# A change to a kernel

A Trainium2 kernel in raw Bass. Each change is traced through the code before it is run; then its result is given, and at the end why.

## The inputs

From the reference program:

~~~python
D_MODEL = 1024
BATCH = 1
SEQ = 512
DEPTH = 2
CHUNK = 64
Q_BLOCK = 128
N_HEADS = 8
QK_NOPE_DIM = 128
QK_ROPE_DIM = 64
V_HEAD_DIM = 128
Q_LORA_RANK = 512
KV_LORA_RANK = 256
ROPE_THETA = 10000.0
MAX_POS_OFFSET = 16384
CONV_WIDTH = 3
D_FF = ((8 * D_MODEL // 3 + 255) // 256) * 256
RMS_EPS = 1e-6
N_MLA_LAYERS = (DEPTH + 1) // 2
N_CONV_LAYERS = DEPTH // 2
MLA_IN_DIM = Q_LORA_RANK + KV_LORA_RANK + QK_ROPE_DIM
kernel_name = "hybrid_mla_shortconv_swiglu_trunk"
_drawn_inputs = setup_inputs
def setup_inputs(seed: int = 0) -> dict:
    key = jax.random.key(seed)
    ks = jax.random.split(key, 24)
    def w(k, shape, fan_in):
        return jax.random.normal(k, shape, jnp.float32) * (fan_in ** -0.5)
    def gain(k, shape):
        return 1.0 + 0.05 * jax.random.normal(k, shape, jnp.float32)
    x = jax.random.normal(ks[0], (BATCH, SEQ, D_MODEL), jnp.float32)
    offset = jax.random.randint(ks[1], (BATCH, 1), 0, MAX_POS_OFFSET, dtype=jnp.int32)
    positions = (offset + jnp.arange(SEQ, dtype=jnp.int32)[None, :]).astype(jnp.int32)
    L_a, L_b = N_MLA_LAYERS, N_CONV_LAYERS
    return {
        "x": x,
        "positions": positions,
        "mla_norm": gain(ks[2], (L_a, D_MODEL)),
        "mla_w_in": w(ks[3], (L_a, D_MODEL, MLA_IN_DIM), D_MODEL),
        "mla_g_cq": gain(ks[4], (L_a, Q_LORA_RANK)),
        "mla_g_ckv": gain(ks[5], (L_a, KV_LORA_RANK)),
        "mla_w_uq": w(ks[6], (L_a, Q_LORA_RANK, N_HEADS * (QK_NOPE_DIM + QK_ROPE_DIM)), Q_LORA_RANK),
        "mla_w_ukv": w(ks[7], (L_a, KV_LORA_RANK, N_HEADS * (QK_NOPE_DIM + V_HEAD_DIM)), KV_LORA_RANK),
        "mla_w_o": w(ks[8], (L_a, N_HEADS * V_HEAD_DIM, D_MODEL), N_HEADS * V_HEAD_DIM),
        "conv_norm": gain(ks[9], (L_b, D_MODEL)),
        "conv_w_in": w(ks[10], (L_b, D_MODEL, 3 * D_MODEL), D_MODEL),
        "conv_w": w(ks[11], (L_b, CONV_WIDTH, D_MODEL), CONV_WIDTH),
        "conv_w_out": w(ks[12], (L_b, D_MODEL, D_MODEL), D_MODEL),
        "ffn_norm": gain(ks[13], (DEPTH, D_MODEL)),
        "ffn_w_gate": w(ks[14], (DEPTH, D_MODEL, D_FF), D_MODEL),
        "ffn_w_up": w(ks[15], (DEPTH, D_MODEL, D_FF), D_MODEL),
        "ffn_w_down": w(ks[16], (DEPTH, D_FF, D_MODEL), D_FF),
        "final_norm": gain(ks[17], (D_MODEL,)),
    }
def setup_inputs(seed=0):
    import zlib
    import numpy as np
    out = dict(_drawn_inputs(seed))
    spreads = {}
    factors = {'mla_norm': 3.256,
     'mla_g_cq': 5.611,
     'mla_g_ckv': 3.639,
     'ffn_norm': 3.196,
     'conv_norm': 4.398}
    for name, (base, spread) in spreads.items():
        noise = np.random.default_rng([zlib.crc32(name.encode()), seed]).standard_normal(out[name].shape)
        drawn = base * np.exp(spread * noise) if base else spread * noise
        out[name] = __import__('jax').numpy.asarray(drawn.astype(out[name].dtype))
    for name, factor in factors.items():
        out[name] = (out[name] * factor).astype(out[name].dtype)
    return out
~~~

## The kernel

This version passes the check below. Parts that the changes do not touch are left out, as marked.

~~~python
from collections import Counter
from contextlib import ExitStack, contextmanager
import math
import numpy as np
import concourse.bass as bass
from concourse import mybir
F32 = mybir.dt.float32
F32R = mybir.dt.float32r
I32 = mybir.dt.int32
ALU = mybir.AluOpType
ACT = mybir.ActivationFunctionType
AX_X = mybir.AxisListType.X
ds = bass.ds
P = 128
SEQ = 512
TOK = SEQ // P
D = 1024
KD = D // P
HEADS, NOPE, ROPE, VDIM = 8, 128, 64, 128
QRANK, KVRANK = 512, 256
KQ, KKV = QRANK // P, KVRANK // P
D_FF = (8 * D // 3 + 255) // 256 * 256
KF = D_FF // P
CONV = 3
EPS = 1e-6
SCALE = 1.0 / math.sqrt(NOPE + ROPE)
HALF = ROPE // 2
SLOT = KD * 2 * P
PAIRS = HEADS // 2
DOWN_K = [range(0, 8), range(8, 16), range(16, KF)]
UQ_N = KQ * 2 * (NOPE + ROPE)
UKV_N = KKV * 2 * (NOPE + VDIM)
KR_N = KD * 2 * ROPE
# ... lines 34 to 44 left out
QN, QR = 0, 2 * SEQ
KN = QR + SEQ
VV = KN + 2 * SEQ
PT = [VV + TOK * 2 * VDIM, VV + TOK * 2 * VDIM + TOK * PT_STEP + P]
OO = PT[1] + TOK * PT_STEP + P
CKV = OO + (HEADS - KKV) * SEQ
MASK_Q = OO + HEADS * SEQ
MASK_K = MASK_Q + P
# ... lines 53 to 62 stand in the diff
def two_pi_parts():
    rest, parts = 2 * math.pi, []
    for _ in range(2):
        exponent = math.floor(math.log2(rest))
# ... lines 67 to 70 left out
class Tally:
    def __init__(self):
        self.base, self.here, self.per, self.i = Counter(), Counter(), {}, None
    def add(self, name, k=1):
        self.here[name] += k
        return self.now(name)
    def now(self, name):
        n = self.base[name] + self.here[name]
        per = self.per.get(name, 0)
        return n if self.i is None or not per else self.i * per + n
    @contextmanager
    def loop(self, engine, rounds, **per):
        self.base, self.here = self.base + self.here, Counter()
        with engine.Fori(0, rounds) as i:
            self.per, self.i = per, i
            yield i
            assert dict(+self.here) == per, (dict(self.here), per)
        self.base += Counter({k: v * rounds for k, v in per.items()})
        self.here, self.per, self.i = Counter(), {}, None
# ... lines 90 to 93 left out
    c0 = PT[h] + qi * P
    return t[:, c0:c0 + TOK * PT_STEP].rearrange("p (j c) -> p j c", j=TOK)[:, 0:qi + 1, 0:P]
def build(nc, x, xt, positions, vectors, weights_in, out):
    with ExitStack() as ctx:
        def sb(name, cols, dt=F32):
            return ctx.enter_context(nc.sbuf_tensor(name, [P, cols], dt))
        def sem(name):
            return ctx.enter_context(nc.semaphore(name))
        xT = sb("xT", KD * SEQ)
        a_hi, a_lo = sb("a_hi", KD * SEQ, F32R), sb("a_lo", KD * SEQ, F32R)
        mid_hi, mid_lo = sb("mid_hi", KF * SEQ, F32R), sb("mid_lo", KF * SEQ, F32R)
        raw = [sb(f"raw{s}", SLOT) for s in range(2)]
        w_hi = [sb(f"w_hi{s}", SLOT, F32R) for s in range(2)]
        w_lo = [sb(f"w_lo{s}", SLOT, F32R) for s in range(2)]
        work = sb("work", 6 * SEQ)
        cos, sin = sb("cos", SEQ), sb("sin", SEQ)
        rstd = sb("rstd", SEQ)
        acc = sb("acc", SEQ)
        sq = sb("sq", SEQ)
        ident, ones = sb("ident", P), sb("ones", P)
# ... lines 114 to 120 stand in the diff
        A, MID = (a_hi, a_lo), (mid_hi, mid_lo)
        LATENT = tuple(t[:, CKV:CKV + KKV * SEQ] for t in MID)
# ... lines 123 to 133 stand in the diff
        def tap(t, m):
            return vec[:, VEC["conv_w"] + t * KD + m:VEC["conv_w"] + t * KD + m + 1]
        def turned_bank(h, qi):
            return bank[TURNED[h][qi]][:, 0:(qi + 1) * P].rearrange("p (j c) -> p j c", c=P)
        x_loaded = [sem(f"x_loaded{m}") for m in range(KD)]
        positions_loaded, vectors_loaded = sem("positions_loaded"), sem("vectors_loaded")
        raw_loaded = [sem(f"raw_loaded{s}") for s in range(2)]
# ... lines 141 to 151 stand in the diff
        hi_taken = sem("hi_taken")
        squared = sem("squared")
        taps_started = sem("taps_started")
# ... lines 155 to 161 stand in the diff
        token_scales = sem("token_scales")
        tile_summed = sem("tile_summed")
        rms_spread = sem("rms_spread")
        rms_done = sem("rms_done")
        silu_done = sem("silu_done")
        angles_ready, trig_done = sem("angles_ready"), sem("trig_done")
        masks_made, ones_made, ident_made = sem("masks_made"), sem("ones_made"), sem("ident_made")
        keys_done = sem("keys_done")
        rope_ready = sem("rope_ready")
# ... lines 171 to 184 left out
        def _(sp):
            T = Tally()
            def load_x(m):
                sp.dma_start(tile(xT, m), xt[m * P:(m + 1) * P, :]).then_inc(x_loaded[m], 16)
            def load(s, c, n=SLOT):
                wait(sp, w_split[s], T.add(f"slot{s}") - 1)
                sp.dma_start(raw[s][:, 0:n].rearrange("p (o n) -> p o n", o=1),
                             weights_in[ds(c, 1), :, 0:n].rearrange("o p n -> p o n")).then_inc(raw_loaded[s], 16)
            def loads(c0, rounds, sizes):
                per = len(sizes)
                with T.loop(sp, rounds, slot0=per // 2, slot1=per // 2) as i:
                    for k, n in enumerate(sizes):
# ... lines 197 to 221 stand in the diff
            for layer in range(2):
                c = loads(c, KF // 2, [SLOT] * 2)
                c = loads(c, 2, DOWN_N * 2)
                if layer == 0:
                    c = loads(c, 8, [SLOT] * 2)
            for m in range(KD):
                sp.wait_ge(y_ready, m + 1)
                sp.dma_start(out[m * P:(m + 1) * P, :], tile(xT, m)).then_inc(out_stored, 16)
# ... lines 230 to 235 stand in the diff
                instruction.then_inc(own, 1)
                n[0] += 1
                pool.wait_ge(own, n[0])
# ... lines 239 to 256 stand in the diff
            T = Tally()
# ... lines 258 to 265 stand in the diff
        def _(pe):
            T = Tally()
            def open_bank(b):
                wait(pe, drained[b], T.add(f"b{b}") - 1)
            def taken(b):
                pe.wait_ge(drained[b], T.now(f"b{b}"))
# ... lines 272 to 275 left out
            def slot(s, c0):
# ... lines 277 to 279 left out
            def chunk(s, banks, buf, ks=range(KD), first=True, last=True, ready=None, n0=0):
                pe.wait_ge(w_split[s], T.add(f"slot{s}"))
                if first:
                    for b in banks:
                        open_bank(b)
                k_tiles(s, banks, buf, ks, first, last, ready, n0).then_inc(chunk_done[s], 1)
            def k_tiles(s, banks, buf, ks, first, last, ready=None, n0=0):
                for n, k in enumerate(ks):
                    if ready is not None:
                        pe.wait_ge(operand_ready, ready + k + 1)
                    for m, b in enumerate(banks):
                        mm = product(bank[b][:, :], slot(s, ((n0 + n) * len(banks) + m) * P), operand(buf, k),
                                     first and n == 0, last and n == len(ks) - 1)
                return mm
            def stat(b, tiles):
                if tiles:
# ... lines 296 to 305 stand in the diff
                for j in range(TOK):
                    pe.wait_ge(token_scales, T.add("scales"))
                    mm = pe.matmul(bank[b][:, j * P:(j + 1) * P], ones[:, :], diagonals[:, j * P:(j + 1) * P], start=True, stop=True)
                mm.then_inc(rms_spread, 1)
# ... lines 310 to 336 stand in the diff
                open_bank(b)
                for k in range(KKV):
# ... lines 339 to 350 stand in the diff
                if m == 0:
                    mm.then_inc(first_query_done, 1)
                if m == 1:
                    mm.then_inc(chunk_done[s], 1)
            def values(s):
                for j in range(TOK):
# ... lines 357 to 359 left out
                    for k in range(KKV):
                        c = tuple(t[:, k * SEQ + j * P:k * SEQ + (j + 1) * P] for t in LATENT)
                        wv = tuple(t[:, (k * 4 + 2) * P:(k * 4 + 4) * P] for t in (w_hi[s], w_lo[s]))
                        mm = product(bank[b][:, j % 2 * 2 * VDIM:(j % 2 + 1) * 2 * VDIM], c, wv, k == 0, k == KKV - 1)
# ... lines 364 to 375 stand in the diff
                        o = bank[qi][:, 0:L]
                        qn = tuple(t[:, QN + h * SEQ + qi * P:QN + h * SEQ + (qi + 1) * P] for t in MID)
                        qr = MID[h][:, QR + qi * P:QR + (qi + 1) * P]
# ... lines 379 to 393 left out
            def heads(turned, values_taken):
                for b, n in values_taken:
                    pe.wait_ge(drained[b], n)
                for h, o in enumerate(HEAD_BANKS):
                    for b, n in turned[h]:
                        pe.wait_ge(drained[b], n)
                    open_bank(o)
                    for j in range(TOK):
                        v0, p0, n = VV + (j * 2 + h) * VDIM, PT[h] + j * SEQ, SEQ - j * P
                        mm = product(bank[o][:, j * P:], tuple(t[:, v0:v0 + VDIM] for t in MID),
                                     tuple(t[:, p0:p0 + n] for t in MID), j == 0, j == TOK - 1)
                    mm.then_inc(head_done, 1)
# ... lines 406 to 421 stand in the diff
            taken(4)
            taken(5)
            with T.loop(pe, PAIRS - 1, slot0=1, slot1=1, rope=1, probs=8, **ROUND_USES):
                values_taken = [(b, T.now(f"b{b}")) for b in V_BANKS]
                scores()
                pe.wait_ge(w_split[0], T.add("slot0"))
# ... lines 428 to 471 left out
            def ffn(made):
# ... lines 473 to 479 left out
                with T.loop(pe, 2, slot0=3, slot1=3, b4=1, b5=1, b6=1, b7=1):
                    for c in range(6):
# ... lines 482 to 484 left out
                        else:
                            pe.wait_ge(w_split[c % 2], T.add(f"slot{c % 2}"))
                            for m, b in enumerate(banks):
                                for n, k in enumerate(ks):
                                    if c < 3 and m == 0:
                                        pe.wait_ge(operand_ready, made + k + 1)
                                    mm = product(bank[b][:, :], slot(c % 2, (n * 2 + m) * P), operand(MID, k), False, k == KF - 1)
                                mm.then_inc((tile_summed, chunk_done[c % 2])[m], 1)
                return made + KF
            made = ffn(made)
# ... lines 495 to 499 left out
            with T.loop(pe, 2, slot0=1, slot1=1, b0=1, b1=1, b2=1, b3=1):
                for s in range(2):
                    chunk(s, CONV_OUT_BANKS[s], MID, ready=made)
# ... lines 503 to 509 stand in the diff
            T = Tally()
            def split(s, n=SLOT):
                k = T.add(f"slot{s}")
                act.wait_ge(raw_loaded[s], (k - 1) * 16)
                act.wait_ge(chunk_done[s], k - 1)
                act.activation(w_hi[s][:, 0:n], raw[s][:, 0:n], ACT.Copy).then_inc(hi_split[s], 1)
            def rms(b, width):
                act.wait_ge(stat_summed, T.add("stat"))
                act.activation(bank[b][:, :], bank[b][:, :], ACT.Sqrt, bias=eps[:, 0:1], scale=1.0 / width).then_inc(rms_done, 1)
            def token_rms_of(b, width):
                act.wait_ge(stat_summed, T.add("stat"))
                act.activation(token_rms[:, :], bank[b][:, 0:TOK], ACT.Sqrt, bias=eps[:, 0:1], scale=1.0 / width).then_inc(drained[b], 1)
            def take(dst, src, scale=1.0):
                act.activation(dst, src, ACT.Copy, scale=scale).then_inc(hi_taken, 1)
            def square(src, dst, ring):
                if ring:
                    wait(act, squares_added, max(0, T.add("added") - ring))
                act.activation(dst, src, ACT.Square).then_inc(squared, 1)
            def banks_used(uses):
                for b, n in uses.items():
                    T.add(b, n)
            def square_drained(b, src, dst, ring):
                act.wait_ge(drained[b], T.add(f"b{b}"))
                square(src, dst, ring)
            def take_x(ms):
                for m in ms:
                    act.wait_ge(x_loaded[m], 16)
                    take(tile(a_hi, m), tile(xT, m), gain("mla_norm", m))
# ... lines 538 to 590 stand in the diff
                    take(tile(mid_hi[:, KN:], h), bank[b][:, :])
            def queries(s):
                for h in range(2):
                    if h == 0:
                        act.wait_ge(first_query_done, T.add("query"))
                    else:
                        act.wait_ge(chunk_done[s], T.now(f"slot{s}"))
                    take(tile(mid_hi[:, QN:], h), bank[Q_BANKS[h]][:, :])
            def values(s):
                act.wait_ge(chunk_done[s], T.now(f"slot{s}"))
                for h, b in enumerate(V_BANKS):
                    take(tile(mid_hi[:, VV:], h), bank[b][:, :])
            def exps(h):
                for qi in range(TOK):
                    act.wait_ge(max_ready, T.add("max"))
                    k, L = h * TOK + qi, (qi + 1) * P
                    act.activation(work[:, PROB[h][qi]:PROB[h][qi] + L], bank[qi][:, 0:L], ACT.Exp, bias=exp_bias[:, k:k + 1],
                                   scale=query_scale[:, qi:qi + 1], accum_out=row_sum[:, k:k + 1]).then_inc(drained[qi], 1)
            def normalised(h):
                for qi in range(TOK):
                    act.wait_ge(inverse_ready, T.add("inverse"))
                    k, pr = h * TOK + qi, work[:, PROB[h][qi]:PROB[h][qi] + (qi + 1) * P]
                    act.activation(pr, pr, ACT.Copy, scale=row_inv[:, k:k + 1]).then_inc(probs_ready, 1)
# ... lines 614 to 617 left out
            def rotary_queries():
                act.wait_ge(rotated, T.add("rotated"))
                for h in range(2):
# ... lines 621 to 627 stand in the diff
            for h in range(2):
                act.activation(tile(a_lo, KQ + KKV + h), tile(work, 2), ACT.Copy,
# ... lines 630 to 637 stand in the diff
                split(1, UKV_N)
                exps(1)
                normalised(1)
# ... lines 641 to 697 left out
        def _(v):
            T = Tally()
            def do(instruction):
                instruction.then_inc(step, 1)
                T.add("step")
            def settle():
                v.wait_ge(step, T.now("step"))
            def drain(b, instruction):
                instruction.then_inc(drained[b], 1)
                T.add(f"b{b}")
            def ready(instruction):
                instruction.then_inc(operand_ready, 1)
                T.add("operand")
            def all_ready():
                v.wait_ge(operand_ready, T.now("operand"))
# ... lines 713 to 715 left out
            def done(s):
                v.wait_ge(chunk_done[s], T.now(f"slot{s}"))
            def split(s, n=SLOT):
                v.wait_ge(hi_split[s], T.add(f"slot{s}") - 1)
                v.tensor_tensor(w_lo[s][:, 0:n], raw[s][:, 0:n], w_hi[s][:, 0:n], ALU.subtract).then_inc(w_split[s], 1)
# ... lines 721 to 733 left out
            def add_squares(buffers):
                for buf in buffers:
                    wait(v, squares_added, T.now("added"))
                    v.wait_ge(squared, T.add("squared"))
                    T.add("added")
                    v.tensor_tensor(acc[:, :], acc[:, :], buf, ALU.add).then_inc(squares_added, 1)
# ... lines 740 to 743 left out
            def scaled(m, b):
                drain(b, v.tensor_tensor(tile(work, m), bank[b][:, :], rstd[:, :], ALU.mult))
            def taken():
                v.wait_ge(hi_taken, T.add("taken"))
            def lo(dst, src, hi):
                return v.tensor_tensor(dst, src, hi, ALU.subtract)
            def rotate(dst, tmp, src, b=None):
                do(v.tensor_tensor(dst, src, cos[:, :], ALU.mult))
                for to, of in SWAPPED:
                    part = v.tensor_tensor(tmp[to, :], src[of, :], sin[of, :], ALU.mult)
                    if to.start and b is not None:
                        drain(b, part)
                        landed(b)
                    else:
                        do(part)
# ... lines 759 to 769 stand in the diff
            v.memset(mask_q[:, 0:P // 2], 1.0)
            v.memset(mask_q[:, P // 2:P], 0.0)
            v.memset(mask_k[:, 0:P // 2], 0.0)
            v.memset(mask_k[:, P // 2:P], MASKED).then_inc(masks_made, 1)
            def first_split(i):
                v.wait_ge(piece_hi, i + 1)
                v.tensor_tensor(piece(w_lo, i), piece(raw, i), piece(w_hi, i), ALU.subtract).then_inc(piece_split[i], 1)
            def x_rest(ms):
                for m in ms:
# ... lines 779 to 794 stand in the diff
            def less_turns(unit):
                do(v.tensor_scalar(turns, angle, 1.0 / (2 * math.pi * unit), ROUND, ALU.mult, ALU.add))
                settle()
# ... lines 798 to 802 left out
            v.wait_ge(positions_loaded, 16)
            do(v.tensor_copy(angle, turns.bitcast(I32)))
            settle()
# ... lines 806 to 851 stand in the diff
                    drain(b, lo(tile(mid_lo[:, KN:], h), bank[b][:, :], tile(mid_hi[:, KN:], h)))
            def queries():
                for h in range(2):
                    b = Q_BANKS[h]
                    taken()
                    drain(b, lo(tile(mid_lo[:, QN:], h), bank[b][:, :], tile(mid_hi[:, QN:], h)))
            def rotate_queries():
                v.wait_ge(rotary_done, T.add("rope"))
                rotate(tile(work, 5), sq[:, :], bank[Q_BANKS[2]][:, :], b=Q_BANKS[2])
            def rotary_queries():
# ... lines 862 to 866 left out
                for h in range(2):
                    for half in (0, ROPE):
                        own_dims, other = (slice(half + g * HALF, half + (g + 1) * HALF) for g in (h, 1 - h))
                        ins = v.tensor_copy(tile(MID[h][:, QR:], 0)[other, :], rest[own_dims, :])
                ins.then_inc(rope_ready, 1)
            def values():
                for h, b in enumerate(V_BANKS):
                    taken()
                    drain(b, lo(tile(mid_lo[:, VV:], h), bank[b][:, :], tile(mid_hi[:, VV:], h)))
# ... lines 876 to 883 left out
            def inverse_sums(h):
                for qi in range(TOK):
                    k = h * TOK + qi
                    v.wait_ge(drained[qi], T.add(f"b{qi}"))
                    v.reciprocal(row_inv[:, k:k + 1], row_sum[:, k:k + 1]).then_inc(inverse_ready, 1)
            def turned(h, tiles):
                for qi in tiles:
                    taken()
                    drain(TURNED[h][qi], lo(turned_view(mid_lo, h, qi), turned_bank(h, qi), turned_view(mid_hi, h, qi)))
            def heads(o):
                for h, b in enumerate(HEAD_BANKS):
                    v.wait_ge(head_done, T.add("heads"))
                    do(v.tensor_copy(HEAD_OUT[0][:, ds(o + h * SEQ, SEQ)], bank[b][:, :]))
                settle()
# ... lines 898 to 919 stand in the diff
                inverse_sums(0)
                row_maxima(1)
                inverse_sums(1)
                turned(0, range(TOK))
                v.wait_ge(rope_ready, T.now("rope"))
# ... lines 925 to 1018 left out
            for c in range(12):
# ... lines 1020 to 1048 left out
                    do(v.tensor_tensor(B[b], B[b], y[b], ALU.mult))
                settle()
                inner_operands(m, 0)
                split(c % 2)
# ... lines 1053 to 1059 stand in the diff
def columns(w, cols):
    return w.reshape(-1, P, w.shape[1])[:, :, cols].transpose(1, 0, 2).reshape(P, -1)
def weight_stream(w):
    def span(c0, n=2 * P):
# ... lines 1064 to 1073 stand in the diff
    latents = [pair(ukv, h, ((0, NOPE), (NOPE, VDIM))) for h in range(0, HEADS, 2)]
    yield from (latents[0], queries[0])
    for q, kv in zip(queries[1:], latents[1:]):
        yield from (q, kv)
# ... lines 1078 to 1098 left out
    for c, chunk in enumerate(chunks):
# ... lines 1100 to 1120 left out
~~~

## The check

Each version is built for the chip and then run in the instruction-level simulator with its race detector on. The run must end, and the outputs must be finite and agree with the reference within bounds. A version can fail by a data race, a semaphore race, a deadlock, NaN or inf, wrong values, a read of memory that it has not written, or a refusal by the build. The simulator fills memory that was never written with NaN and refuses most reads of bytes that still belong to an earlier tile.

## Change 1, to the kernel above

~~~diff
--- before.py
+++ after.py
@@ -53,10 +53,11 @@
 assert MASK_K + P <= KF * SEQ
 PI_BELOW = 3.1415925
 ROUND = 1.5 * 2.0 ** 23
-FIRST_PIECES = ((0, 0, 1), (0, 1, 4), (0, 4, KD), (1, 0, 4), (1, 4, KD))
+FIRST_PIECES = ((0, 0, 256), (0, 256, 1024), (0, 1024, 2048), (1, 0, KR_N))
 WARM_UP = 17
 MASKED = -float(2.0 ** 93)
 Q_BANKS, K_BANKS, V_BANKS, TURNED, HEAD_BANKS = (4, 5, 6), (1, 2), (4, 5), ((7, 0, 7, 0), (7, 0, 6, 0)), (3, 7)
+LATENT_BANKS, KEY_BANK, CQ_BANKS = (4, 5), 6, (1, 2, 0, 3)
 W_O_BANKS, DOWN_BANKS, CONV_OUT_BANKS = ((4, 5), (2, 6)), ((4, 5), (6, 7)), ((0, 1), (2, 3))
 ROUND_USES = dict(b0=6, b1=3, b2=3, b3=3, b4=2, b5=2, b6=2, b7=4)
 PROB = [[h * 1280 + x for x in (0, 128, 384, 768)] for h in range(2)]
@@ -114,7 +115,11 @@
         vec = sb("vec", N_COLS)
         row_max, exp_bias, row_sum, row_inv = (sb(n, 8) for n in ("row_max", "exp_bias", "row_sum", "row_inv"))
         token_rms = sb("token_rms", TOK)
-        token_sum = sb("token_sum", TOK + 1)
+        token_sum = sb("token_sum", TOK)
+        x_scale, x_scale2, latent_sum, latent_rms, latent_scale = (
+            sb(n, TOK) for n in ("x_scale", "x_scale2", "latent_sum", "latent_rms", "latent_scale"))
+        query_sum = sb("query_sum", TOK)
+        act_scratch = sb("act_scratch", 1)
         query_scale = sb("query_scale", TOK)
         eps = sb("eps", 1)
         bank = [ctx.enter_context(nc.psum_tensor(f"bank{b}", [P, SEQ], F32)) for b in range(8)]
@@ -123,11 +128,11 @@
         HEAD_OUT = tuple(t[:, OO:OO + HEADS * SEQ] for t in MID)
         def tile(t, m, n=SEQ):
             return t[:, m * SEQ:m * SEQ + n]
-        x_tokens = [(work[:, j * D:(j + 1) * D], j, slice(0, D)) for j in range(TOK - 1)]
-        x_tokens += [(acc[:, :], TOK - 1, slice(0, SEQ)), (sq[:, :], TOK - 1, slice(SEQ, D))]
+        x_tokens = [work[:, j % 3 * D:(j % 3 + 1) * D] for j in range(TOK)]
+        query_squares = [acc[:, :], sq[:, :], sq[:, :], rstd[:, :]]
         def piece(t, i):
-            s, k0, k1 = FIRST_PIECES[i]
-            return t[s][:, k0 * 2 * P:k1 * 2 * P]
+            s, c0, c1 = FIRST_PIECES[i]
+            return t[s][:, c0:c1]
         def gain(name, m):
             return vec[:, ds(m + VEC[name], 1)] if not isinstance(m, int) else vec[:, VEC[name] + m:VEC[name] + m + 1]
         SWAPPED = ((slice(0, ROPE), slice(ROPE, P)), (slice(ROPE, P), slice(0, ROPE)))
@@ -141,11 +146,12 @@
         piece_loaded = [sem(f"piece_loaded{i}") for i in range(len(FIRST_PIECES))]
         piece_hi = sem("piece_hi")
         piece_split = [sem(f"piece_split{i}") for i in range(len(FIRST_PIECES))]
-        tokens_loaded = [sem(f"tokens_loaded{i}") for i in range(TOK + 1)]
-        tokens_squared, tokens_summed = sem("tokens_squared"), sem("tokens_summed")
+        tokens_loaded = [sem(f"tokens_loaded{j}") for j in range(TOK)]
+        tokens_squared = sem("tokens_squared")
+        latent_squared, latent_added = sem("latent_squared"), sem("latent_added")
         hi_split = [sem(f"hi_split{s}") for s in range(2)]
         w_split = [sem(f"w_split{s}") for s in range(2)]
-        piece_split[2], piece_split[4] = w_split
+        piece_split[2], piece_split[3] = w_split
         chunk_done = [sem(f"chunk_done{s}") for s in range(2)]
         drained = [sem(f"drained{b}") for b in range(8)]
         operand_ready = sem("operand_ready")
@@ -155,7 +161,6 @@
         query_squares_added = sem("query_squares_added")
         squares_added = sem("squares_added")
         stat_summed = sem("stat_summed")
-        latent_scaled = sem("latent_scaled")
         key_rotated = sem("key_rotated")
         key_rest, key_ready = sem("key_rest"), sem("key_ready")
         rotated = sem("rotated")
@@ -197,25 +202,27 @@
                         load(k % 2, i * per + (c0 + k), n)
                 return c0 + rounds * per
             def load_piece(i):
-                sl, k0, k1 = FIRST_PIECES[i]
-                sp.dma_start(piece(raw, i), weights_in[sl, :, k0 * 2 * P:k1 * 2 * P]).then_inc(piece_loaded[i], 16)
+                sl, c0, c1 = FIRST_PIECES[i]
+                sp.dma_start(piece(raw, i), weights_in[sl, :, c0:c1]).then_inc(piece_loaded[i], 16)
+            load_piece(0)
             load_x(0)
             sp.dma_start(vec[:, :], vectors).then_inc(vectors_loaded, 16)
-            load_piece(0)
+            load_piece(1)
             load_x(1)
-            load_piece(1)
             load_x(2)
             load_x(3)
             load_piece(2)
             for m in range(4, KD):
                 load_x(m)
             load_piece(3)
-            load_piece(4)
-            for i, (to, j, cols) in enumerate(x_tokens):
-                sp.dma_start(to, x[j * P:(j + 1) * P, cols]).then_inc(tokens_loaded[i], 16)
             T.add("slot0")
             T.add("slot1")
-            for c, n in [(2, SLOT), (3, KR_N), (4, UKV_N), (5, UQ_N)]:
+            load(0, 2)
+            for j in range(TOK):
+                if j == 3:
+                    sp.wait_ge(tokens_squared, 1)
+                sp.dma_start(x_tokens[j], x[j * P:(j + 1) * P, :]).then_inc(tokens_loaded[j], 16)
+            for c, n in [(3, SLOT), (4, UKV_N), (5, UQ_N)]:
                 load(c % 2, c, n)
             c = loads(6, PAIRS - 1, [UQ_N, UKV_N])
             c = loads(c, 2, [SLOT] * 2)
@@ -230,6 +237,7 @@
             sp.wait_ge(out_stored, 16 * KD)
         @block.gpsimd
         def _(pool):
+            pool.wait_ge(piece_hi, 2)
             pool.dma_start(sin[:, :].bitcast(I32), positions.partition_broadcast(P)).then_inc(positions_loaded, 16)
             n = [0]
             def do(instruction):
@@ -239,18 +247,21 @@
             do(pool.memset(ident[:, :], 0.0))
             pool.affine_select(out=ident[:, :], in_=ident[:, :], compare_op=ALU.not_equal, fill=1.0, base=0,
                                pattern=[[-1, P]], channel_multiplier=1).then_inc(ident_made, 1)
-            for m in range(1, KQ):
-                pool.wait_ge(squared, KKV + m + 1)
+            def add_query_squares(m):
+                pool.wait_ge(squared, m + 1)
                 if m > 1:
                     pool.wait_ge(query_squares_added, m - 1)
-                pool.tensor_tensor(acc[:, :], acc[:, :], sq[:, :], ALU.add).then_inc(query_squares_added, 1)
+                pool.tensor_tensor(acc[:, :], acc[:, :], query_squares[m], ALU.add).then_inc(query_squares_added, 1)
+            add_query_squares(1)
             key, turned_key, part = tile(work, 0), tile(work, 1), tile(work, 2)
             pool.wait_ge(trig_done, 3)
-            pool.wait_ge(drained[0], 2)
+            pool.wait_ge(drained[KEY_BANK], 1)
             do(pool.tensor_tensor(turned_key, key, cos[:, :], ALU.mult))
             for to, of in SWAPPED:
                 do(pool.tensor_tensor(part[to, :], key[of, :], sin[of, :], ALU.mult))
             pool.tensor_tensor(turned_key, turned_key, part, ALU.add).then_inc(key_rotated, 1)
+            for m in range(2, KQ):
+                add_query_squares(m)
             def split(s, n=SLOT):
                 pool.wait_ge(hi_split[s], T.add(f"slot{s}") - 1)
                 pool.tensor_tensor(w_lo[s][:, 0:n], raw[s][:, 0:n], w_hi[s][:, 0:n], ALU.subtract).then_inc(w_split[s], 1)
@@ -258,8 +269,10 @@
             T.add("slot0", 3)
             T.add("slot1", 3)
             split(0, UQ_N)
-            with T.loop(pool, PAIRS - 1, slot0=1, slot1=1):
+            T.add("rope")
+            with T.loop(pool, PAIRS - 1, slot0=1, slot1=1, rope=1):
                 split(1, UKV_N)
+                pool.wait_ge(rope_ready, T.add("rope"))
                 split(0)
             split(1)
         @block.tensor
@@ -296,10 +309,10 @@
                     pe.wait_ge(squares_added, T.add("added", tiles))
                 open_bank(b)
                 pe.matmul(bank[b][:, :], ones[:, :], acc[:, :], start=True, stop=True).then_inc(stat_summed, 1)
-            def token_stat(b):
+            def token_stat(b, squares):
                 open_bank(b)
                 for j in range(TOK):
-                    mm = pe.matmul(bank[b][:, j:j + 1], acc[:, j * P:(j + 1) * P], ones[:, 0:1], start=True, stop=True)
+                    mm = pe.matmul(bank[b][:, j:j + 1], squares[:, j * P:(j + 1) * P], ones[:, 0:1], start=True, stop=True)
                 mm.then_inc(stat_summed, 1)
             def spread(b, diagonals):
                 open_bank(b)
@@ -310,27 +323,28 @@
             pe.wait_ge(ones_made, 1)
             for _ in range(WARM_UP):
                 pe.matmul(bank[7][:, 0:P], ones[:, :], ones[:, :], start=True, stop=True)
-            def first_chunk(s, banks, ready):
-                T.add(f"slot{s}")
-                for b in banks:
-                    open_bank(b)
-                for i, (at, k0, k1) in enumerate(FIRST_PIECES):
-                    if at == s:
-                        pe.wait_ge(piece_split[i], 1)
-                        mm = k_tiles(s, banks, A, range(k0, k1), k0 == 0, k1 == KD, ready, n0=k0)
-                mm.then_inc(chunk_done[s], 1)
-            first_chunk(0, [0, 1], 0)
-            first_chunk(1, [2, 3], None)
+            T.add("slot0")
+            T.add("slot1")
+            for b in LATENT_BANKS:
+                open_bank(b)
+            for i, (k0, k1) in enumerate(((0, 1), (1, 4), (4, KD))):
+                pe.wait_ge(piece_split[i], 1)
+                mm = k_tiles(0, LATENT_BANKS, A, range(k0, k1), k0 == 0, k1 == KD, 0, n0=k0)
+            mm.then_inc(chunk_done[0], 1)
+            pe.wait_ge(piece_split[3], 1)
+            open_bank(KEY_BANK)
+            k_tiles(1, [KEY_BANK], A, range(KD), True, True).then_inc(chunk_done[1], 1)
+            pe.wait_ge(latent_added, 1)
+            token_stat(7, acc)
+            pe.wait_ge(w_split[0], T.add("slot0"))
+            for b in CQ_BANKS[:2]:
+                open_bank(b)
+            k_tiles(0, CQ_BANKS[:2], A, range(KD // 2), True, False)
             spread(7, sq)
-            pe.wait_ge(w_split[0], T.add("slot0"))
-            open_bank(4)
-            open_bank(5)
-            k_tiles(0, [4, 5], A, range(KD // 2), True, False)
-            pe.wait_ge(squares_added, T.add("added", KKV - 1))
-            token_stat(6)
-            k_tiles(0, [4, 5], A, range(KD // 2, KD), False, True, n0=KD // 2).then_inc(chunk_done[0], 1)
-            spread(7, sq)
-            chunk(1, [0], A)
+            spread(0, acc)
+            k_tiles(0, CQ_BANKS[:2], A, range(KD // 2, KD), False, True, n0=KD // 2).then_inc(chunk_done[0], 1)
+            chunk(1, CQ_BANKS[2:], A)
+            query_latents = [(b, T.now(f"b{b}")) for b in CQ_BANKS]
             made = KD
             def key(s, h):
                 b = K_BANKS[h]
@@ -339,12 +353,13 @@
                     mm = product(bank[b][:, :], slot(s, (k * 4 + h) * P), operand(LATENT, k), k == 0, k == KKV - 1)
                 if h == 1:
                     mm.then_inc(keys_done, 1)
-            def query(s, m, ready=None):
+                return mm
+            def query(s, m, latents=None):
                 b = Q_BANKS[m]
                 open_bank(b)
                 for k in range(KQ):
-                    if ready is not None:
-                        pe.wait_ge(operand_ready, ready + k + 1)
+                    if latents is not None:
+                        pe.wait_ge(drained[latents[k][0]], latents[k][1])
                     mm = product(bank[b][:, :], slot(s, (k * 3 + m) * P), operand(A, k), k == 0, k == KQ - 1)
                 if m == 2:
                     mm.then_inc(rotary_done, 1)
@@ -364,12 +379,11 @@
                 mm.then_inc(chunk_done[s], 1)
             def scores():
                 queries = [T.now("b4") - 1, T.now("b5") - 1]
+                keys = [T.now(f"b{b}") for b in K_BANKS]
                 pe.wait_ge(rope_ready, T.add("rope"))
                 for h in range(2):
                     pe.wait_ge(drained[Q_BANKS[h]], queries[h])
-                    if h == 0:
-                        taken(K_BANKS[0])
-                        taken(K_BANKS[1])
+                    pe.wait_ge(drained[K_BANKS[h]], keys[h])
                     for qi in range(TOK):
                         L = (qi + 1) * P
                         open_bank(qi)
@@ -406,16 +420,15 @@
             pe.wait_ge(w_split[0], T.add("slot0"))
             pe.wait_ge(operand_ready, made + KKV)
             made += KKV
+            values(0)
             key(0, 0)
             key(0, 1)
-            values(0)
+            pe.wait_ge(w_split[1], T.add("slot1"))
+            query(1, 2, query_latents)
+            query(1, 0)
             pe.wait_ge(query_squares_added, KQ - 1)
-            token_stat(7)
-            pe.wait_ge(w_split[1], T.add("slot1"))
-            query(1, 2, ready=made)
-            query(1, 0)
+            token_stat(7, acc)
             query(1, 1)
-            made += KQ
             pe.wait_ge(key_ready, 2)
             pe.wait_ge(masks_made, 1)
             pe.wait_ge(ident_made, 1)
@@ -503,7 +516,7 @@
             made += KD
             made = ffn(made)
             pe.wait_ge(squares_added, T.add("added", KD))
-            token_stat(0)
+            token_stat(0, acc)
             spread(1, work)
         @block.scalar
         def _(act):
@@ -538,53 +551,58 @@
             def first_split(i):
                 act.wait_ge(piece_loaded[i], 16)
                 act.activation(piece(w_hi, i), piece(raw, i), ACT.Copy).then_inc(piece_hi, 1)
+            def idle_sqrt():
+                act.activation(act_scratch[:, :], eps[:, :], ACT.Sqrt)
+            act.wait_ge(ones_made, 1)
+            idle_sqrt()
+            first_split(0)
             act.wait_ge(vectors_loaded, 16)
             take_x([0])
-            first_split(0)
-            take_x([1])
             first_split(1)
-            take_x([2, 3])
+            take_x([1, 2, 3])
             first_split(2)
             take_x(range(4, KD))
             first_split(3)
-            first_split(4)
             T.add("slot0")
             T.add("slot1")
-            for i, (tokens, j, _) in enumerate(x_tokens):
-                act.wait_ge(tokens_loaded[i], 16)
-                act.activation(tokens, tokens, ACT.Square, accum_out=token_sum[:, i:i + 1]).then_inc(tokens_squared, 1)
+            act.wait_ge(chunk_done[0], 1)
+            for b, squares in zip(LATENT_BANKS, (acc, sq)):
+                act.activation(squares[:, :], bank[b][:, :], ACT.Square).then_inc(latent_squared, 1)
             split(0)
-            act.wait_ge(tokens_summed, 1)
-            act.activation(token_rms[:, :], token_sum[:, 0:TOK], ACT.Sqrt, bias=eps[:, 0:1], scale=1.0 / D).then_inc(rms_done, 1)
-            T.add("rms")
+            for j in range(TOK):
+                act.wait_ge(tokens_loaded[j], 16)
+                act.activation(x_tokens[j], x_tokens[j], ACT.Square, accum_out=token_sum[:, j:j + 1]).then_inc(tokens_squared, 1)
+            act.wait_ge(tokens_squared, TOK)
+            act.activation(token_rms[:, :], token_sum[:, :], ACT.Sqrt, bias=eps[:, 0:1], scale=1.0 / D).then_inc(rms_done, 1)
+            act.wait_ge(drained[7], T.add("b7"))
+            act.activation(latent_rms[:, :], latent_sum[:, :], ACT.Sqrt, bias=eps[:, 0:1], scale=1.0 / KVRANK).then_inc(rms_done, 1)
+            split(1)
             act.wait_ge(rms_spread, 1)
-            act.activation(rstd[:, :], bank[7][:, :], ACT.Copy).then_inc(drained[7], 1)
-            T.add("b7")
-            square_drained(0, tile(work, KQ), acc[:, :], 0)
-            square_drained(1, tile(work, KQ + 1), sq[:, :], 1)
-            split(1, KR_N)
+            act.activation(sq[:, :], bank[7][:, :], ACT.Copy).then_inc(drained[7], 1)
+            act.wait_ge(rms_spread, 2)
+            act.activation(rstd[:, :], bank[0][:, :], ACT.Copy).then_inc(drained[0], 1)
             act.wait_ge(angles_ready, 1)
             act.activation(sin[:, :], cos[:, :], ACT.Sin, scale=vec[:, SIGN:SIGN + 1]).then_inc(trig_done, 1)
             act.activation(cos[:, :], cos[:, :], ACT.Abs).then_inc(trig_done, 1)
             act.wait_ge(trig_done, 2)
             act.activation(cos[:, :], cos[:, :], ACT.Sin, bias=vec[:, HALF_PI:HALF_PI + 1], scale=-1.0).then_inc(trig_done, 1)
-            token_rms_of(6, KVRANK)
-            square_drained(2, work[:, 0:SEQ], acc[:, :], 0)
-            act.wait_ge(rms_spread, 2)
-            square_drained(3, tile(work, 1), sq[:, :], 0)
-            act.wait_ge(latent_scaled, 1)
-            take(tile(LATENT[0], 0), tile(work, KQ))
-            act.wait_ge(drained[7], T.add("b7"))
-            take(tile(LATENT[0], 1), tile(work, KQ + 1))
+            idle_sqrt()
+            for t, b in enumerate(LATENT_BANKS):
+                act.wait_ge(drained[b], T.add(f"b{b}"))
+                take(tile(LATENT[0], t), tile(work, KQ + t))
             split(0, UKV_N)
-            for m in (2, 3):
-                act.wait_ge(query_squares_added, m - 1)
-                square_drained(2 + m, tile(work, m), sq[:, :], 0)
+            for m in range(2):
+                square(bank[CQ_BANKS[m]][:, :], query_squares[m], 0)
             split(1, UQ_N)
-            act.wait_ge(chunk_done[1], T.now("slot1") - 1)
-            for m in range(KQ):
-                take(tile(a_hi, m), tile(work, m), gain("mla_g_cq", m))
-            banks_used(dict(b0=1, b6=1))
+            for m, b in enumerate(CQ_BANKS):
+                if m == 2:
+                    act.wait_ge(query_squares_added, 1)
+                if m == 3:
+                    act.wait_ge(drained[KEY_BANK], 1)
+                if m >= 2:
+                    square(bank[b][:, :], query_squares[m], 0)
+                take(tile(a_hi, m), bank[b][:, :], gain("mla_g_cq", m))
+            banks_used(dict(b0=2, b1=1, b2=1, b3=1, b6=1, b7=1))
             def keys():
                 act.wait_ge(keys_done, T.add("keys"))
                 for h, b in enumerate(K_BANKS):
@@ -621,7 +639,6 @@
                     take(tile(MID[h][:, QR:], 0), tile(work, 5))
             values(0)
             keys()
-            token_rms_of(7, QRANK)
             act.wait_ge(key_rotated, 1)
             take(tile(a_hi, KQ + KKV), tile(work, 1))
             act.wait_ge(key_rest, 1)
@@ -630,8 +647,11 @@
                                scale=vec[:, HEAD_MASK + h:HEAD_MASK + h + 1]).then_inc(key_ready, 1)
             rotary_queries()
             queries(1)
+            act.wait_ge(drained[7], T.add("b7"))
+            act.activation(token_rms[:, :], query_sum[:, :], ACT.Sqrt, bias=eps[:, 0:1], scale=1.0 / QRANK).then_inc(rms_done, 1)
+            T.add("stat", 2)
             split(0, UQ_N)
-            banks_used(dict(b1=1, b2=1, b4=2, b5=2, b6=1, b7=1))
+            banks_used(dict(b1=1, b2=1, b4=2, b5=2, b6=1))
             with T.loop(act, PAIRS - 1, slot0=1, slot1=1, keys=1, query=1, max=8, inverse=8, turned=8, rotated=1, **ROUND_USES):
                 exps(0)
                 normalised(0)
@@ -759,11 +779,12 @@
                 settle()
                 v.tensor_tensor(dst, dst, tmp, ALU.add).then_inc(rotated, 1)
                 T.add("rotated")
-            def diagonals(dst):
-                do(v.reciprocal(query_scale[:, :], token_rms[:, :]))
-                settle()
+            def diagonals(dst, scale):
                 for j in range(TOK):
-                    v.tensor_scalar(dst[:, j * P:(j + 1) * P], ident[:, :], query_scale[:, j:j + 1], None, ALU.mult).then_inc(token_scales, 1)
+                    v.tensor_scalar(dst[:, j * P:(j + 1) * P], ident[:, :], scale[:, j:j + 1], None, ALU.mult).then_inc(token_scales, 1)
+            def small(instruction):
+                do(instruction)
+                settle()
             v.memset(eps[:, :], EPS)
             v.memset(ones[:, :], 1.0).then_inc(ones_made, 1)
             mask_q, mask_k = (mid_hi[:, c:c + P].bitcast(F32) for c in (MASK_Q, MASK_K))
@@ -779,16 +800,14 @@
                     taken()
                     ready(v.scalar_tensor_tensor(tile(a_lo, m), tile(xT, m), gain("mla_norm", m), tile(a_hi, m).bitcast(F32),
                                                  ALU.mult, ALU.subtract))
+            first_split(0)
             v.wait_ge(vectors_loaded, 16)
             x_rest([0])
-            first_split(0)
-            x_rest([1])
             first_split(1)
-            x_rest([2, 3])
+            x_rest([1, 2, 3])
             first_split(2)
             x_rest(range(4, KD))
             first_split(3)
-            first_split(4)
             T.add("slot0")
             T.add("slot1")
             angle, turns = cos[:, :], sin[:, :]
@@ -806,46 +825,38 @@
             do(v.tensor_scalar(angle, angle, vec[:, FREQ:FREQ + 1], None, ALU.mult))
             settle()
             less_turns(2048.0)
-            v.wait_ge(tokens_squared, TOK + 1)
-            v.tensor_tensor(token_sum[:, TOK - 1:TOK], token_sum[:, TOK - 1:TOK], token_sum[:, TOK:TOK + 1], ALU.add).then_inc(tokens_summed, 1)
+            v.wait_ge(latent_squared, KKV)
+            v.tensor_tensor(acc[:, :], acc[:, :], sq[:, :], ALU.add).then_inc(latent_added, 1)
             split(0)
+            v.wait_ge(rms_done, T.add("rms"))
+            small(v.reciprocal(x_scale[:, :], token_rms[:, :]))
+            small(v.tensor_tensor(x_scale2[:, :], x_scale[:, :], x_scale[:, :], ALU.mult))
+            v.wait_ge(stat_summed, 1)
+            drain(7, v.tensor_tensor(latent_sum[:, :], bank[7][:, 0:TOK], x_scale2[:, :], ALU.mult))
+            v.wait_ge(rms_done, T.add("rms"))
+            small(v.reciprocal(latent_scale[:, :], latent_rms[:, :]))
+            small(v.tensor_tensor(latent_scale[:, :], latent_scale[:, :], x_scale[:, :], ALU.mult))
             v.wait_ge(ident_made, 1)
-            v.wait_ge(rms_done, T.add("rms"))
-            diagonals(sq)
+            diagonals(sq, latent_scale)
+            diagonals(acc, x_scale)
             less_turns(1.0)
             v.tensor_scalar(angle, angle, PI_BELOW, -PI_BELOW, ALU.min, ALU.max).then_inc(angles_ready, 1)
+            split(1)
             v.wait_ge(drained[7], T.add("b7"))
-            scaled(4, 0)
-            scaled(5, 1)
-            T.add("squared")
-            add_squares([sq[:, :]])
-            done(1)
-            scaled(0, 2)
-            scaled(1, 3)
-            v.wait_ge(drained[6], T.add("b6"))
-            diagonals(sq)
-            split(1, KR_N)
-            v.wait_ge(rms_spread, 2)
-            for t in range(KKV):
-                c = tile(work, KQ + t)
-                ins = v.scalar_tensor_tensor(c, c, gain("mla_g_ckv", t), bank[7][:, :], ALU.mult, ALU.mult)
-                if t == 0:
-                    ins.then_inc(latent_scaled, 1)
-                else:
-                    drain(7, ins)
-            done(0)
-            scaled(2, 4)
-            scaled(3, 5)
+            for t, b in enumerate(LATENT_BANKS):
+                drain(b, v.scalar_tensor_tensor(tile(work, KQ + t), bank[b][:, :], gain("mla_g_ckv", t), sq[:, :], ALU.mult, ALU.mult))
+            v.wait_ge(drained[0], T.add("b0"))
+            scaled(0, KEY_BANK)
             for t in range(KKV):
                 taken()
                 ready(lo(tile(LATENT[1], t), tile(work, KQ + t), tile(LATENT[0], t)))
             split(0, UKV_N)
             split(1, UQ_N)
-            T.add("squared")
-            for t in range(KQ):
+            for m, b in enumerate(CQ_BANKS):
                 taken()
-                ready(v.scalar_tensor_tensor(tile(a_lo, t), tile(work, t), gain("mla_g_cq", t), tile(a_hi, t).bitcast(F32),
-                                             ALU.mult, ALU.subtract))
+                drain(b, v.scalar_tensor_tensor(tile(a_lo, m), bank[b][:, :], gain("mla_g_cq", m), tile(a_hi, m).bitcast(F32),
+                                                ALU.mult, ALU.subtract))
+            T.add("squared", KQ)
             def keys():
                 for h, b in enumerate(K_BANKS):
                     taken()
@@ -898,22 +909,22 @@
                 for h, b in enumerate(HEAD_BANKS):
                     hi_t, lo_t = (t[:, ds(o + h * SEQ, SEQ)] for t in HEAD_OUT)
                     drain(b, lo(lo_t, bank[b][:, :], hi_t))
-            all_ready()
-            v.wait_ge(squared, T.add("squared", KQ - 1))
-            scaled(0, 0)
+            def key_take():
+                taken()
+                lo(tile(work, 2), tile(work, 1), tile(a_hi, KQ + KKV)).then_inc(key_rest, 1)
             values()
             keys()
-            taken()
-            lo(tile(work, 2), tile(work, 1), tile(a_hi, KQ + KKV)).then_inc(key_rest, 1)
+            key_take()
             v.wait_ge(trig_done, 3)
+            v.wait_ge(query_squares_added, KQ - 1)
             rotate_queries()
             rotary_queries()
             queries()
-            v.wait_ge(drained[7], T.add("b7"))
-            do(v.reciprocal(query_scale[:, :], token_rms[:, :]))
-            settle()
-            do(v.tensor_scalar(query_scale[:, :], query_scale[:, :], SCALE, None, ALU.mult))
-            settle()
+            v.wait_ge(stat_summed, 2)
+            drain(7, v.tensor_tensor(query_sum[:, :], bank[7][:, 0:TOK], x_scale2[:, :], ALU.mult))
+            v.wait_ge(rms_done, T.add("rms"))
+            small(v.reciprocal(query_scale[:, :], token_rms[:, :]))
+            small(v.scalar_tensor_tensor(query_scale[:, :], query_scale[:, :], SCALE, x_scale[:, :], ALU.mult, ALU.mult))
             T.add("slot0")
             with T.loop(v, PAIRS - 1, slot0=1, slot1=1, taken=16, step=13, scores=8, heads=2, rope=1, rotated=1, **ROUND_USES) as i:
                 row_maxima(0)
@@ -1053,7 +1064,8 @@
             conv_out()
             ffn(None)
             v.wait_ge(drained[0], T.add("b0"))
-            diagonals(work)
+            small(v.reciprocal(query_scale[:, :], token_rms[:, :]))
+            diagonals(work, query_scale)
             v.wait_ge(rms_spread, 3)
             for m in range(KD):
                 v.scalar_tensor_tensor(tile(xT, m), tile(xT, m), gain("final_norm", m), bank[1][:, :], ALU.mult, ALU.mult).then_inc(y_ready, 1)
@@ -1064,10 +1076,10 @@
         return list(range(c0, c0 + n))
     w_in, uq, ukv = w["mla_w_in"][0], w["mla_w_uq"][0], w["mla_w_ukv"][0]
     yield columns(w_in, span(QRANK))
+    rotary = QRANK + KVRANK
+    yield columns(w_in, span(rotary, HALF) * 2 + span(rotary + HALF, HALF) * 2)
     yield columns(w_in, span(0))
     yield columns(w_in, span(2 * P))
-    rotary = QRANK + KVRANK
-    yield columns(w_in, span(rotary, HALF) * 2 + span(rotary + HALF, HALF) * 2)
     def pair(weight, h, parts):
         return columns(weight, [c for at, n in parts for g in (h, h + 1) for c in span(g * sum(n for _, n in parts) + at, n)])
     queries = [pair(uq, h, ((0, NOPE), (NOPE, HALF), (NOPE + HALF, HALF))) for h in range(0, HEADS, 2)]
~~~

### Trace

1. Hunks in order.
- FIRST_PIECES becomes four column ranges. LATENT_BANKS (4,5), KEY_BANK 6 and CQ_BANKS (1,2,0,3) are new.
- Small buffers are added: x_scale, x_scale2, latent_sum, latent_rms, latent_scale, query_sum, act_scratch. token_sum shrinks.
- x_tokens become four [P,1024] views in `work`, with token tile 3 reusing tile 0.
- Semaphores latent_squared and latent_added come in. tokens_summed and latent_scaled go.
- SP: loads are reordered, and one wait on tokens_squared is added.
- Pool: waits are added on piece_hi and rope_ready, and the square additions are reordered around the key rotation.
- PE: latent, key and query-latent chunks are reordered, values run before keys, and scores waits are split by head.
- ACT and DVE: squares are taken from unscaled banks and scales are combined at [P,4]. The weight stream puts rotary columns second.

2. Weight layout. Slot 0 is 2048 columns, and pieces 0:256, 256:1024 and 1024:2048 hold k=0, k=1..3 and k=4..7. KR_N = 8*2*64 = 1024, and `k_tiles(1, [KEY_BANK], ...)` reads n*128 for n=0..7, ending at 1024. Chunks 2 and 3 are spans 0 and 256, matching banks 1,2 and then 0,3. The order agrees.

3. Space. Large buffers in KiB: xT 16, a 32, mid 88 (KF=22), slots 48, work 12, cos/sin 4, rstd/acc/sq 6, ident/ones 1. That is 207, or 211968 bytes. The Trainium skill's SBUF page gives about 208 KiB usable, leaving about 900 bytes. The vectors named in the code need roughly 75 columns (300 bytes; the N_COLS line is left out). The row buffers take 128 and the other small ones 152, for about 580 bytes, or about 800 with 32-byte rounding. It fits on that count. The allocator's rounding is not printed, so a small risk stays.

4. Do the slot semaphores agree? w_split[0] reaches 1 at piece 2, and w_split[1] reaches 1 at piece 3. SP `load(0, 2)` waits 1. ACT `split(0)` has k=2, so it waits raw_loaded 16 and chunk_done[0] 1. PE waits w_split[0] 2. For slot 1, ACT waits chunk_done[1] 1, which the key matmul supplies. Pool skips 3 and 3, then waits hi_split[0] >= 3, met by ACT's splits of chunks 2, 4 and 6.

5. Can SP's token wait lock the queue? Tile 3 waits tokens_squared 1. ACT needs only chunk 2 and token 0 for that, both queued earlier. Chunk 3 follows and is needed only by the later `split(1)`. The overwrite of work[0:1024] is ordered after token 0's square. No cycle.

6. Bank counts. Bank 7: token_stat use 1 is drained by DVE latent_sum, spread use 2 by ACT's copy to sq, and query stat use 3 by DVE query_sum. ACT waits 1, adds one through banks_used, then waits 3. DVE goes 1, 2, 3. Bank 0: the spread is drained by ACT, then `chunk(1, CQ_BANKS[2:])` waits drained[0] 1 and DVE drains it to 2. query_latents is (1,1),(2,1),(0,2),(3,1), each drained after a_lo is written. ACT's banks_used gives b0=2, b1=b2=b3=1, b6=1, equal to PE's counts.

7. acc and sq lifetimes. ACT writes both, DVE adds them after latent_squared 2, and PE reads acc after latent_added. DVE rewrites acc as a diagonal only after `v.wait_ge(stat_summed, 1)`. PE consumes token_scales 1..4 from sq and 5..8 from acc. ACT overwrites sq after rms_spread 1, and acc after rms_spread 2. It squares into sq only after waiting drained[4] and drained[5], whose DVE instructions read sq.

8. Query squares. m=0 goes to acc and m=1 to sq, and Pool waits squared 2. m=2 into sq waits query_squares_added 1. m=3 into rstd waits drained[6] 1, the increment of `scaled(0, KEY_BANK)`, the last reader of rstd. Pool adds m=2 and m=3 after squared 3 and 4. DVE uses sq as scratch in rotate_queries after query_squares_added 3. ACT's squared total is 4, and `T.add("squared", KQ)` matches.

9. Who tells ACT that banks 1,2,0,3 are full? `split(0, UKV_N)` has k=3 and waits chunk_done[0] 2 before the squares of banks 1 and 2. `split(1, UQ_N)` waits chunk_done[1] 2 before banks 0 and 3, and before a_hi is overwritten under PE. DVE reads each bank only after the matching take, so no two engines share a bank unordered.

10. `values(0)` now increments chunk_done[0] to 3 before both keys have read slot 0. Could ACT overwrite w_hi[0] early? Its next split(0, UQ_N) follows `keys()`, which waits keys_done, incremented by the last key matmul. Pool's w_lo[0] write waits hi_split behind that. Closed by `act.wait_ge(keys_done, ...)`.

11. Chain at the middle. ACT tokens -> rms_done 1 -> DVE x_scale, x_scale2, then stat_summed 1 -> drained[7] 1 -> ACT latent_rms -> rms_done 2 -> diagonals -> spreads. ACT `split(1)` comes before its rms_spread wait and DVE's split(1) after angles_ready, so neither holds the other. Pool's first addition needs no key result, and the key rotation needs only trig_done 3 and drained[6] 1.

12. Pool rope wait: base 1, so the trips wait 2, 3 and 4. DVE increments rope_ready once before the loop and once per trip, reaching 4. Trip i's rotation uses slot 0 weights split before trip i's Pool `split(0)`. No cycle.

13. Scores: keys is recorded before open_bank raises banks 1 and 2. Head 0 waits keys[0] and head 1 waits keys[1] before its key is read. The first trip's queries are also covered by taken(4), taken(5).

14. Counters. operand_ready loses four increments on DVE, and PE drops `made += KQ`. stat_summed is 2 and ACT adds 2. rms_done is 3, with DVE waiting 1, 2, 3. ACT's old `T.add("rms")` disappears; any use of that counter by ACT lies in lines left out. rms_spread reaches 3 at the end and token_scales 12.

15. Arithmetic. Latent scale is x_scale / sqrt(sum*x_scale^2/256 + eps), the composed norm. The query scale carries x_scale once, and the raw queries are scaled per row in the exponential. The key uses x_scale. New DVE operations have at most one PSUM tensor, and Pool touches only SBUF. act_scratch is written only, and eps precedes ones_made on DVE.

16. Forecast: every printed count closes. The riskiest new access is the slot 0 reuse after the early chunk_done[0], closed by the keys_done wait. The remaining doubt is the narrow space margin and the left-out ACT lines. A pass is expected.

Verdict before the run: it passes the check (chance of passing: 80 in 100).

### Result

The version passed the check. It also gave the right result on a Trainium2 chip.

## Why change 1 passed

A near version failed with a data race:

~~~text
PsumBankConflict: PSUM bank conflict (core 0): DVE READ(bank0) and the earlier Activation READ(bank0) both use PSUM bank 0, partitions 0-31, and nothing orders them: the earlier instruction is Activation instruction #40 and engine DVE is only synchronized with Activation instructions through #38.
Prior Instruction I-3296 : ACT Activation wait:S[query_squares_added]>=1 out=[dt.float32@sq_set:[[512, 128], [1, 512]]] in=[dt.float32@bank0_set:[[512, 128], [1, 512]], 0, 1, 0] func=ActivationFunctionType.Square  update:S[squared]++1
[cut]
~~~

From that version to this one:

~~~diff
--- before.py
+++ after.py
@@ -596,11 +596,11 @@
             split(1, UQ_N)
             for m, b in enumerate(CQ_BANKS):
-                take(tile(a_hi, m), bank[b][:, :], gain("mla_g_cq", m))
-            for m in range(2, KQ):
                 if m == 2:
                     act.wait_ge(query_squares_added, 1)
                 if m == 3:
                     act.wait_ge(drained[KEY_BANK], 1)
-                square(bank[CQ_BANKS[m]][:, :], query_squares[m], 0)
+                if m >= 2:
+                    square(bank[b][:, :], query_squares[m], 0)
+                take(tile(a_hi, m), bank[b][:, :], gain("mla_g_cq", m))
             banks_used(dict(b0=2, b1=1, b2=1, b3=1, b6=1, b7=1))
             def keys():
~~~

The tightest place is the second pair of query latents, in banks 0 and 3. ACT reads each twice (a Square for the statistic, a Copy for `a_hi`), and DVE then reads the same bank for `a_lo`.

DVE's only guard there is `taken()`, which counts `hi_taken`. That increment is attached to the Copy alone. In this version `if m >= 2: square(bank[b][:, :], query_squares[m], 0)` stands before `take(...)`. ACT is strict FIFO by the skill, and the message's "synchronized with Activation instructions through #38" shows that the checker lets a wait on one ACT instruction cover earlier ones. So the Copy's increment covers the Square.

The near version issued all four takes and then the squares. The third take released DVE's read of bank 0 while the later Square, I-3296 (Activation instruction #40, waiting `query_squares_added>=1`, writing `sq`), was uncovered. Bank 3 had the same shape; no message names it.

The rule is in the message and in the skill's PSUM page: two engines on one bank and quadrant must be ordered, reads against reads included. Banks 1 and 2 are safe because both their squares precede every take of the query latents.

The trace in hindsight. The forecast was right. Step 9 came nearest to deciding the case, but its reason is incomplete: "DVE reads each bank only after the matching take, so no two engines share a bank unordered" rests on a premise that holds equally in the near version, which raced. What closes it is that the Square of banks 0 and 3 precedes that take, which the step never says. Step 8 treats those squares only for their destinations. Step 16 names slot 0 reuse as the riskiest access instead.

The pass settles step 3's space margin, which rested on the left-out N_COLS line and an unprinted rounding, and step 14's doubt about left-out uses of ACT's counter.

To carry over. When one engine reads a PSUM bank twice and another engine is released by a semaphore on only one of those reads, check that the signalling read is the last one issued. A wait on it covers earlier compute instructions of that engine, not later ones, and two engines' reads still conflict.
